# A change to a kernel

A Trainium2 kernel in raw Bass. Each change is traced through the code before it is run; then its result is given, and at the end why.

## The inputs

From the reference program:

~~~python
D_MODEL = 1024
BATCH = 1
SEQ = 256
DEPTH = 1
RET_HEADS = 4
RET_QK_DIM = 128
RET_V_DIM = 256
RET_CHUNK = 128
RET_QK_W = RET_HEADS * RET_QK_DIM
RET_V_W = RET_HEADS * RET_V_DIM
NA_HEADS = 8
NA_HEAD_DIM = 64
NA_W = NA_HEADS * NA_HEAD_DIM
GRID_W = 64
NA_WIN_ROWS = 8
NA_WIN_COLS = 16
NA_Q_BLOCK_COLS = 16
NA_K_BLOCK_COLS = 32
NA_REL_ROWS = 2 * NA_WIN_ROWS - 1
NA_REL_COLS = 2 * NA_WIN_COLS - 1
D_FF = 2816
RMS_EPS = 1e-6
ROPE_BASE = 10000.0
NEG_INF = -1e30
MIX_SPLITS = (RET_QK_W, RET_QK_W, RET_V_W, RET_V_W, NA_W, NA_W, NA_W, D_MODEL, D_MODEL)
MIX_IN_W = sum(MIX_SPLITS)
DEPTH_2 = 2
N_MIXERS = 2
N_A = (DEPTH_2 + 1) // 2
N_B = DEPTH_2 // 2
WIDTH = 3 * D_MODEL // 2
LRU_HEADS = 12
LRU_BLOCK = WIDTH // LRU_HEADS
CONV_A = 4
CONV_B = 3
LRU_C = 8.0
NORM_EPS = 1e-6
_drawn_inputs = setup_inputs
def setup_inputs(seed=0):
    out = dict(first_inputs(seed))
    for name, value in second_inputs(seed + 1).items():
        if name != "x":
            out[name + "_2"] = value
    return out
def setup_inputs(seed=0):
    import zlib
    import numpy as np
    out = dict(_drawn_inputs(seed))
    spreads = {}
    factors = {'na_rel_bias': 8.0,
     'ffn2_post_norm': 3.031,
     'norm_g_2': 3.491,
     'a_conv_b_2': 3.123,
     'a_gate_b_2': 8.0,
     'final_g_2': 2.836}
    for name, (base, spread) in spreads.items():
        noise = np.random.default_rng([zlib.crc32(name.encode()), seed]).standard_normal(out[name].shape)
        drawn = base * np.exp(spread * noise) if base else spread * noise
        out[name] = __import__('jax').numpy.asarray(drawn.astype(out[name].dtype))
    for name, factor in factors.items():
        out[name] = (out[name] * factor).astype(out[name].dtype)
    return out
~~~

## The kernel

This version passes the check below. Parts that the changes do not touch are left out, as marked.

~~~python
from contextlib import ExitStack
import numpy as np
import concourse.bass as bass
from concourse import mybir
F32 = mybir.dt.float32
F32R = mybir.dt.float32r
ALU = mybir.AluOpType
ACT = mybir.ActivationFunctionType
P = 128
S = 256
T = S // P
DM = 1024
KD = DM // P
FF = 2816
W2 = 1536
CH = W2 // P
RH, RQ, RV = 4, 128, 256
# ... lines 18 to 29 left out
UNIT = 512
GROUP = 4 * UNIT
RING = 6
STAGES = [("f1_in", 22), ("f1_out", 11), ("mix_in", 26), ("na_out", 2), ("ret_out", 4), ("mix_out", 4),
          ("f2_in", 22), ("f2_out", 11), ("a_in", 12), ("a_out", 6), ("b_in", 24), ("b_out", 6)]
NG = sum(n for _, n in STAGES)
FIRST_GROUP = {name: sum(n for _, n in STAGES[:i]) for i, (name, _) in enumerate(STAGES)}
GROUPS = dict(STAGES)
ACC_READERS = {"f1_in": "V" * 11, "f1_out": "V", "mix_in": "AVVVVVVVVAAAA", "na_out": "V", "mix_out": "V",
               "f2_in": "V" * 11, "f2_out": "V", "a_in": "AA", "a_out": "V", "b_in": "V" * 2, "b_out": "V"}
ACC_ORDER = "".join(ACC_READERS.values())
# ... lines 41 to 51 stand in the diff
TILES_BEFORE = {"f1_in": 0, "f2_in": TILES}
TURNS = (TILES + 1) // 2
QUADS = P // 32
MOVES = QUADS * QUADS
A_STRAIGHT, A_PAIRS = 4, 8
B_STRAIGHT, B_PAIRS = 4, 20
RELEASE = []
for _name, _n in STAGES:
    for _g in range(_n):
        if _name == "a_in" and _g >= A_STRAIGHT:
            RELEASE.append(("pair", _g - A_STRAIGHT + 1))
        elif _name == "b_in" and _g >= B_STRAIGHT:
# ... lines 64 to 75 left out
NEXT_GROUP = [FIRST_GROUP[name] for name in ("f1_in", "mix_in", "f2_in", "a_in", "b_in")] + [NG]
# ... lines 77 to 83 left out
def build(nc, first_in, weights, x_turned_in, x_in, gain0_in, gains, rot_in, colmask_in, dist_in, decay_in, lam_in, bias_in, gate_w_in,
          gate_b_in, conv_a_in, conv_ab_in, conv_b_in, out):
    with ExitStack() as ctx:
        base = nc.sbuf_base + (-nc.sbuf_base) % 32
        cursor = [base]
        def at(name, shape, dt, offset):
            return nc.alloc_sbuf_tensor_at(name, shape, dt, offset=offset)
# ... lines 91 to 96 left out
        def sem(name):
            return ctx.enter_context(nc.semaphore(name))
# ... lines 99 to 101 left out
        xT = sb("xT", [P, KD, 2, S], F32R)
# ... lines 103 to 108 left out
        gain0 = sb("gain0", [P, KD])
# ... lines 110 to 115 left out
        logit = sb("logit", [P, 2 * RH + CH])
        ls = [sb(f"ls{i}", [P, 2 * RH + CH]) for i in range(5)]
# ... lines 118 to 129 left out
        ret_sumsq = sb("ret_sumsq", [P, T, RH])
        ret_std = sb("ret_std", [P, T, RH])
        ret_rstd = sb("ret_rstd", [P, T, RH])
# ... lines 133 to 135 left out
        area = cursor[0] + (base - cursor[0]) % 1024
# ... lines 137 to 141 left out
        x_turned = at("x_turned", [P, KD // 2, 2, S], F32, temp_at)
# ... lines 143 to 146 left out
        turned = at("turned", [P, 2, 4, T, QUADS, 32], F32, area + 51200)
        hT_raw = at("hT_raw", [P, FF // P, T, QUADS, 32], F32, area + 22528)
        warm = at("warm", [P, P + 256], F32, area + 63488)
        nqT = at("nqT", [P, UNITS, P], F32, area)
        nkT = at("nkT", [P, NH // 2, S], F32, area + 8192)
# ... lines 152 to 159 stand in the diff
        ynaT_hi = at("ynaT_hi", [P, NH // 2, S], F32R, area + 12288)
        ynaT_lo = at("ynaT_lo", [P, NH // 2, S], F32R, temp_at + 4096)
        decay = at("decay", [P, RH, T, S], F32, area + 32768)
        decay_lo = at("decay_lo", [P, RH, T, S], F32R, area + 32768)
# ... lines 164 to 167 left out
        y_ret = at("y_ret", [P, T, RH * RV], F32, area + 40960)
        nv_b = [at(f"nv_b{b}", [P, NH * ND], F32, place)
                for b, place in enumerate((area + 49152, area + 51200, area + 64512, temp_at + 2048))]
        stage = at("stage", [P, T, 512], F32, area + 53248)
# ... lines 172 to 195 left out
        acc = ctx.enter_context(nc.psum_tensor("acc", [P, T, 2, UNIT], F32))
        aux = ctx.enter_context(nc.psum_tensor("aux", [P, 4, UNIT], F32))
# ... lines 198 to 212 left out
        bank_full = sem("bank_full")
        bank_hi = sem("bank_hi")
        bank_free = sem("bank_free")
        consts_in = sem("consts_in")
        x_landed = [sem(f"x_landed{t}") for t in range(T)]
        turned_landed = [sem(f"turned_landed{j}") for j in range(KD // 2)]
# ... lines 219 to 245 left out
        rot_done = sem("rot_done")
# ... lines 247 to 252 left out
        nv_spread = sem("nv_spread")
        nqk_copied = sem("nqk_copied")
        o_full = sem("o_full")
        y_hi = sem("y_hi")
        y_taken = sem("y_taken")
# ... lines 258 to 263 stand in the diff
        conv_head = sem("conv_head")
        g_full = sem("g_full")
        g_taken = sem("g_taken")
        iu_ready = sem("iu_ready")
        et_ready = sem("et_ready")
# ... lines 269 to 303 left out
        def _(sp):
# ... lines 305 to 320 left out
            for j in range(2, KD // 2):
                load_turned(j)
            for g in range(1, 3):
                for half, done in enumerate((part_landed[g - 1], landed[g])):
                    part = slice(half * GROUP // 2, (half + 1) * GROUP // 2)
                    sp.dma_start(raw[:, g, part], weights[g - 1][:, part]).then_inc(done, 16)
# ... lines 327 to 337 left out
            for h in range(2):
                sp.wait_ge(xn_ready, 2 * 2 * 5 + h + 1)
                part = slice(h * DM // 2, (h + 1) * DM // 2)
# ... lines 341 to 345 left out
        def _(pool):
# ... lines 347 to 360 left out
            for dst, src in ((colmask, colmask_in), (conv_a, conv_a_in), (conv_ab, conv_ab_in),
                             (conv_b, conv_b_in), (gate_b, gate_b_in), (rot, rot_in)):
                pool.dma_start(dst[:], src).then_inc(consts_in, 16)
            pool.dma_start(logit[:, 0:2 * RH], decay_in.partition_broadcast(P)).then_inc(consts_in, 16)
            pool.dma_start(logit[:, 2 * RH:], lam_in).then_inc(consts_in, 16)
# ... lines 366 to 371 left out
            def move_tiles(before):
                for p in range(TURNS):
                    chunks = 4 * p, min(4 * p + 4, FF // P)
                    n = chunks[1] - chunks[0]
                    pool.wait_ge(tile_turned, before + chunks[1] // 2)
                    for i in range(QUADS):
                        for q in range(QUADS):
                            quad = slice(32 * q, 32 * q + 32)
                            pool.dma_start(hT_raw[quad, chunks[0]:chunks[1], :, i, :].rearrange("p c t b -> p (c t) b"),
# ... lines 381 to 384 left out
            move_tiles(0)
            pool.wait_ge(bank_full, FIRST_FILL["t1"] + 4)
            pool.dma_start(dist[:], dist_in).then_inc(dist_in_s, 16)
            g.memset(nqT[64:128, :, 0:64], 0.0).then_inc(pad_set, 1)
# ... lines 389 to 394 stand in the diff
                    pool.wait_ge(consts_in, 16 * 8)
                if s >= 2:
                    pool.wait_ge(s_reduced, s - 1)
                g.tensor_tensor(bias_m[:, s % 2], bias_raw[:, s % 2],
# ... lines 399 to 402 left out
            mask_bias(1)
            for n in range(2 * T):
                t = n % T
                pool.wait_ge(acc_free_dve[t], ACC_ORDER[:FIRST_ACC["mix_in"] + (2, 5)[n // T]].count("V"))
# ... lines 407 to 416 stand in the diff
            pool.wait_ge(x_ready, 2 * 2 + 1)
            pool.dma_start(gate_w[:], gate_w_in).then_inc(gate_w_in_s, 16)
            pool.wait_ge(xn_ready, 16)
            load_gains(4, None, 7)
            def input_gates(chunks):
                for ch in chunks:
# ... lines 423 to 429 left out
        def _(act):
# ... lines 431 to 433 left out
            def round_group(g):
                act.wait_ge(landed[g % RING], 16 * (g // RING + 1))
                a.activation(w_hi[:, g % RING], raw[:, g % RING], ACT.Copy).then_inc(hi_done, 1)
# ... lines 437 to 440 left out
            def take_hi(stage_name, n, dst, bank, source=None, scale=1.0):
                act.wait_ge(bank_full, FIRST_FILL[stage_name] + n + 1)
                a.activation(dst, source if source is not None else aux[:, bank], ACT.Copy, scale=scale)\
                    .then_inc(bank_hi, 1)
            def norm(n, post, factor, stage_name):
# ... lines 446 to 462 left out
                def parts(t):
                    if n == 5:
                        return
                    for h in range(2):
                        take_hi(f"t{n}", 2 * t + h, xT_hi[:, 4 * h:4 * h + 4, t * P:(t + 1) * P], 2 * t + h,
                                source=aux[:, 2 * t + h].rearrange("p (c q) -> p c q", c=4))
# ... lines 469 to 483 left out
            def opening():
# ... lines 485 to 496 left out
                def round_unit(j):
                    act.wait_ge(unit_landed[j], 16)
                    part = slice(j * UNIT, (j + 1) * UNIT)
                    a.activation(w_hi[:, 0, part], raw[:, 0, part], ACT.Copy).then_inc(unit_hi, 1)
                def round_half(g, half):
                    part = slice(half * GROUP // 2, (half + 1) * GROUP // 2)
                    act.wait_ge(part_landed[g - 1] if g and half == 0 else landed[g], 16)
                    a.activation(w_hi[:, g, part], raw[:, g, part], ACT.Copy)\
# ... lines 505 to 524 left out
            def swiglu(which, normed):
# ... lines 526 to 539 left out
                def hidden_hi(j):
                    p = j // 2
                    act.wait_ge(tiles_moved[p % 2], 16 * MOVES * (before // TILES * TURNS // 2 + p // 2 + 1))
                    a.activation(hT_hi[:, 2 * j:2 * j + 2, :], hT_raw[:, 2 * j:2 * j + 2].rearrange("p c t i b -> p c (t i b)"),
                                 ACT.Copy).then_inc(tile_hi, 1)
# ... lines 545 to 585 left out
            def pair_hi(p):
# ... lines 587 to 589 left out
                for e in range(2):
                    i = a.activation(ynaT_hi[64 * e:64 * e + 64, p, :], aux[64 * e:64 * e + 64, 3, e * S:(e + 1) * S],
                                     ACT.Copy)
                i.then_inc(y_hi, 1)
            def ret_squares(h):
                act.wait_ge(bank_full, FIRST_FILL["rp"] + h + 1)
                for t in range(T):
                    i = a.activation(rot_b[:, t, 0:RV], aux[:, 0, t * RV:(t + 1) * RV], ACT.Square,
# ... lines 598 to 603 left out
            for c in range(13):
                for t in range(T):
# ... lines 606 to 608 left out
                    source = acc[:, t, par]
                    act.wait_ge(acc_full[t], c0 + c + 1)
                    if c == 0:
                        act_frees(t, a.activation(nv[:, t], source, ACT.Copy))
                    elif c in (2, 3):
                        for half in range(2):
                            a.activation(nqk_part[:, t, half], acc[:, t, half, S:2 * S], ACT.Copy,
                                         scale=ND ** -0.5 if c == 3 else 1.0).then_inc(nqk_copied, 1)
                    elif c in (5, 6):
                        a.activation(rv_hi[:, t, (c - 5) * 512:(c - 4) * 512], source, ACT.Copy).then_inc(rv_hi_done, 1)
                    elif c in (7, 8):
                        i = a.activation(y_ret[:, t, (c - 7) * 512:(c - 6) * 512], source, ACT.Tanh, scale=0.5)
                        i.then_inc(gate_ready[t], 1)
                    elif c >= 9:
                        dst, col = (m_ret, c - 9) if c < 11 else (m_na, c - 11)
                        act_frees(t, a.activation(dst[:, t, col * 512:(col + 1) * 512], source, ACT.Tanh, scale=0.5))
                    if 3 <= slot < 3 + RH:
# ... lines 626 to 633 left out
                    if 13 <= slot < 13 + RH:
                        h = slot - 13
                        act.wait_ge(bank_free, FIRST_FILL["rs"] + h + 1)
                        a.activation(decay_hi[h][:], decay[:, h], ACT.Copy).then_inc(decay_hi_done, 1)
                    if 18 <= slot < 22:
                        ret_squares(slot - 18)
# ... lines 640 to 651 stand in the diff
                    take_hi("merged", 2 * t + h, xT_hi[:, 4 * h:4 * h + 4, t * P:(t + 1) * P], 2 * t + h,
                            source=aux[:, 2 * t + h].rearrange("p (c q) -> p c q", c=4), scale=0.5)
                if t == 0:
                    round_to(FIRST_GROUP["mix_out"] + 4)
# ... lines 656 to 659 left out
            g0, c0, f0 = FIRST_GROUP["a_in"], FIRST_ACC["a_in"], FIRST_FILL["a_in"]
            def conv_start(f):
                if f < A_STRAIGHT:
                    act.wait_ge(bank_full, f0 + f + 1)
                else:
                    act.wait_ge(pair_full, f - A_STRAIGHT + 1)
                source = aux[:, f % 2] if f < A_STRAIGHT else pair_bank(f - A_STRAIGHT)
                for k in range(2):
                    ch = 2 * f + k
                    a.activation(u[:, ch], source[:, k * S:(k + 1) * S], ACT.Identity,
                                 bias=conv_ab[:, ch:ch + 1], scale=conv_a[:, ch, 3:4]).then_inc(conv_head, 1)
            def gates_of(ch):
                act.wait_ge(g_full, ch + 1)
                for k in range(2):
                    i = a.activation(ri[:, ch, k], aux[:, 2 + ch % 2, k * S:(k + 1) * S],
# ... lines 675 to 682 left out
            def gated_hi(n):
                act.wait_ge(yg_ready, n + 1)
                a.activation(yT_hi[:, 2 * n:2 * n + 2, :], yg[n].rearrange("p (c q) -> p c q", c=2), ACT.Copy)\
# ... lines 686 to 690 left out
            def stage_columns(c, t):
                act.wait_ge(acc_full[t], c0 + c + 1)
                act_frees(t, a.activation(a_stage[c][:, t], acc[:, t, c], ACT.Copy))
# ... lines 694 to 750 left out
            round_to(FIRST_GROUP["b_in"] + 1)
            load_sqrt()
            norm(*NORMS[4])
            g0, c0, f0 = FIRST_GROUP["b_in"], FIRST_ACC["b_in"], FIRST_FILL["b_in"]
            prods0 = ACC_ORDER[:c0].count("V")
            def b_gates(j, par, t):
# ... lines 757 to 759 left out
                a.activation(b_gate[:, t, P:2 * P], acc[:, t, par, 3 * P:4 * P], ACT.Copy).then_inc(gate_ready[t], 1)
            def b_hi(j, par):
                act.wait_ge(b_y_ready, 1 + j)
                dst = yT_hi[:, j, :] if isinstance(j, int) else yT_hi[:, bass.ds(j, 1), :].rearrange("p a q -> p (a q)")
                a.activation(dst, b_y[:, par], ACT.Copy).then_inc(bank_hi, 1)
            def b_second_parts(n):
                for half in range(2):
                    act.wait_ge(b_half_full, 2 * n + half + 1)
                    a.activation(b_parts[:, n % 2, half], acc[:, n % 2, half, S:2 * S], ACT.Copy)\
# ... lines 769 to 813 left out
        def _(dve):
# ... lines 815 to 817 left out
            def low_group(g, slot):
                dve.wait_ge(hi_done, g + 1)
                v.tensor_tensor(w_lo[:, slot], raw[:, slot], w_hi[:, slot].bitcast(F32), ALU.subtract)\
# ... lines 821 to 825 left out
            def low_half(g, half):
                assert split[0] == g
                slot, part = g % RING, slice(half * GROUP // 2, (half + 1) * GROUP // 2)
# ... lines 829 to 832 left out
                i = v.tensor_tensor(w_lo[:, slot, part], raw[:, slot, part], w_hi[:, slot, part].bitcast(F32),
                                    ALU.subtract)
# ... lines 835 to 839 left out
            def take_lo(stage_name, q, dst, hi, source, scale=None):
                dve.wait_ge(bank_hi, FIRST_SPLIT[stage_name] + q + 1)
                if scale is None:
                    i = v.tensor_tensor(dst, source, hi.bitcast(F32), ALU.subtract)
                else:
                    i = v.scalar_tensor_tensor(dst, source, scale, hi.bitcast(F32), ALU.mult, ALU.subtract)
                i.then_inc(bank_free, 1)
            def norm(n, post, factor, stage_name):
                posts = {1: 0, 2: 1, 3: 2}
                after = NEXT_GROUP[n]
                for t in range(T):
# ... lines 851 to 872 left out
                    for h in range(2):
                        part = slice(h * 512, (h + 1) * 512)
                        v.scalar_tensor_tensor(tmp[:, t, part], x[:, t, part], rstd[:, 2 + t:3 + t],
                                               gain_pre[:, part], ALU.mult, ALU.mult).then_inc(xn_ready, 1)
                    if n < 5:
                        for h in range(2):
                            cols = slice(t * P, (t + 1) * P)
                            take_lo(f"t{n}", 2 * t + h, xT_lo[:, 4 * h:4 * h + 4, cols],
                                    xT_hi[:, 4 * h:4 * h + 4, cols],
                                    aux[:, 2 * t + h].rearrange("p (c q) -> p c q", c=4))
                    if t == 0:
                        low_to(after + 3)
            def opening():
                def x_lo(j):
                    for e in range(2):
# ... lines 888 to 892 left out
                        i = v.scalar_tensor_tensor(xT_lo[:, k, :], x_turned[:, j, e], gain0[:, k:k + 1],
                                                   xT_hi[:, k, :].bitcast(F32), ALU.mult, ALU.subtract)
                    i.then_inc(xn_ready, 1)
                def low_unit(j):
                    dve.wait_ge(unit_hi, j + 1)
                    part = slice(j * UNIT, (j + 1) * UNIT)
                    v.tensor_tensor(w_lo[:, 0, part], raw[:, 0, part], w_hi[:, 0, part].bitcast(F32), ALU.subtract)\
# ... lines 900 to 926 left out
            def log_rates():
# ... lines 928 to 938 left out
                step(v.tensor_scalar(lrate[:], log_gamma[:, 2 * RH:], 8.0, None, ALU.mult))
                step(v.tensor_scalar(lrate_half[:], log_gamma[:, 2 * RH:], 4.0, None, ALU.mult))
                step(v.tensor_scalar(gate_b[:, :, 1], gate_b[:, :, 1], 0.5, None, ALU.mult))
            def swiglu(which):
# ... lines 943 to 951 left out
                def turn_tile(j):
# ... lines 953 to 955 left out
                    if p >= 2 and j % 2 == 0:
                        dve.wait_ge(tiles_moved[p % 2], 16 * MOVES * (before // TILES * TURNS // 2 + p // 2))
                    v.transpose(turned[:, p % 2, j % 2 * 2:j % 2 * 2 + 2].rearrange("p c t q b -> p (c t q b)"),
                                prod[:, j % 2].rearrange("p c t n -> p (c t n)")).then_inc(tile_turned, 1)
                def hidden_lo(j):
                    chunks = slice(2 * j, 2 * j + 2)
                    dve.wait_ge(tile_hi, before + j + 1)
                    v.tensor_tensor(hT_lo[:, chunks, :], hT_raw[:, chunks].rearrange("p c t i b -> p c (t i b)"),
                                    hT_hi[:, chunks, :].bitcast(F32), ALU.subtract).then_inc(tile_lo, 1)
# ... lines 965 to 1005 left out
            def copy_fill(name, n, copies):
                dve.wait_ge(bank_full, FIRST_FILL[name] + n + 1)
                for k, (dst, src) in enumerate(copies):
                    i = v.tensor_copy(dst, src)
                i.then_inc(bank_free, 1)
            def heads_of(bank):
                return aux[:, bank].rearrange("p (c q) -> p c q", c=4)
            def rotate(t, par, n):
                source = acc[:, t, par].rearrange("p (h s i) -> p h s i", h=RH, s=2)
                turned = rot_b[:, t].rearrange("p (h s i) -> p h s i", h=RH, s=2)
                v.tensor_tensor(stage[:, t].rearrange("p (a i) -> p a i", a=2 * RH),
                                acc[:, t, par].rearrange("p (a i) -> p a i", a=2 * RH),
                                rot[:, t, 0:1].to_broadcast([P, 2 * RH, 64]), ALU.mult)
                v.tensor_tensor(turned[:, :, 0], source[:, :, 1], rot[:, t, 2:3].to_broadcast([P, RH, 64]), ALU.mult)
                i = v.tensor_tensor(turned[:, :, 1], source[:, :, 0], rot[:, t, 1:2].to_broadcast([P, RH, 64]),
                                    ALU.mult)
                i.then_inc(acc_free_dve[t], 1)
            for c in range(13):
                for t in range(T):
                    par, slot = c % 2, 2 * c + t
                    if 2 <= slot < 2 + RH:
                        dve.wait_ge(dist_in_s, 16)
                        for h in (slot - 2,):
                            step(v.tensor_scalar(decay[:, h], dist[:, 0], log_gamma[:, h:h + 1], None, ALU.mult))
                            v.scalar_tensor_tensor(decay[:, h].rearrange("p a q -> p (a q)"),
                                                   dist[:, 1].rearrange("p a q -> p (a q)"),
                                                   log_gamma[:, RH + h:RH + h + 1],
# ... lines 1033 to 1038 left out
                        v.tensor_scalar(prob[:, n % 2], prob[:, n % 2], prob_rec[:, n:n + 1], None, ALU.mult)\
                            .then_inc(p_scaled, 1)
                    if slot == 2:
                        dve.wait_ge(acc_full[t], c0 + c + 1)
                        rotate(t, par, 0)
# ... lines 1044 to 1051 stand in the diff
                            dve.wait_ge(pad_set, 2)
                        for half in range(2):
                            p = 2 * t + half
                            dve.wait_ge(nqk_copied, p + 1)
                            queries = nqT[:, NB * p:NB * (p + 1)].rearrange("p b (e r c) -> p e r b c", e=2, r=GR)
                            for e in range(2):
                                rows = slice(64 * e, 64 * e + 64)
# ... lines 1059 to 1070 left out
                    if c in (5, 6):
                        part = slice((c - 5) * 512, (c - 4) * 512)
                        dve.wait_ge(rv_hi_done, 2 * (c - 5) + t + 1)
                        v.tensor_tensor(rv_lo[:, t, part], acc[:, t, par], rv_hi[:, t, part].bitcast(F32), ALU.subtract)\
                            .then_inc(acc_free_dve[t], 1)
                    if c in (7, 8):
                        dve.wait_ge(gate_ready[t], GATES_MIX + c - 6)
                        part = y_ret[:, t, (c - 7) * 512:(c - 6) * 512]
                        v.scalar_tensor_tensor(part, part, 1.0, acc[:, t, par], ALU.add, ALU.mult)\
                            .then_inc(acc_free_dve[t], 1)
# ... lines 1081 to 1089 stand in the diff
                        if s - 1 >= 2:
                            dve.wait_ge(o_full, s - 2)
                        v.tensor_copy(probT[:, (s - 1) % 2], aux[:, 2, 0:P]).then_inc(pT_copied, 1)
                    if 0 <= s < UNITS:
# ... lines 1094 to 1097 left out
                        v.tensor_tensor_reduce(out=neg_s[:, s % 2], in0=aux[:, 1, 0:P],
# ... lines 1099 to 1101 left out
                    if 12 <= slot < 16:
                        h = slot - 12
                        dve.wait_ge(bank_full, FIRST_FILL["rs"] + h + 1)
                        if h == 0:
                            dve.wait_ge(decay_done, RH)
                        flat = decay[:, h].rearrange("p a q -> p (a q)")
                        v.scalar_tensor_tensor(flat, aux[:, 0], RQ ** -0.5, flat, ALU.mult, ALU.mult)\
                            .then_inc(bank_free, 1)
                    if 14 <= slot < 14 + RH:
                        h = slot - 14
                        dve.wait_ge(decay_hi_done, h + 1)
                        v.tensor_tensor(decay_lo[:, h], decay[:, h], decay_hi[h][:].bitcast(F32), ALU.subtract)\
                            .then_inc(decay_lo_done, 1)
                    if 0 <= s - 2 < UNITS and (s - 2) % NB == NB - 1:
                        p = (s - 2) // NB
                        dve.wait_ge(y_hi, p + 1)
                        for e in range(2):
                            rows, cols = slice(64 * e, 64 * e + 64), slice(e * S, (e + 1) * S)
                            i = v.tensor_tensor(ynaT_lo[rows, p, :], aux[rows, 3, cols],
                                                ynaT_hi[rows, p, :].bitcast(F32), ALU.subtract)
                        i.then_inc(y_taken, 1)
                    if 18 <= slot < 22:
                        h = slot - 18
                        dve.wait_ge(ret_sq, h + 1)
                        for tt in range(T):
                            part = y_ret[:, tt, h * RV:(h + 1) * RV]
                            i = v.tensor_tensor(part, part, aux[:, 0, tt * RV:(tt + 1) * RV], ALU.mult)
                        i.then_inc(bank_free, 1)
                        if h == RH - 1:
                            dve.wait_ge(bank_free, FIRST_FILL["rp"] + RH)
                    if slot == 22:
                        dve.wait_ge(ret_std_s, 1)
                        step(v.reciprocal(ret_rstd[:], ret_std[:]))
                        for tt in range(T):
                            for h in range(RH):
# ... lines 1137 to 1150 stand in the diff
                v.scalar_tensor_tensor(m_na[:, t], m_na[:, t], 1.0, acc[:, t].rearrange("p h n -> p (h n)"),
                                       ALU.add, ALU.mult).then_inc(acc_free_dve[t], 1)
            for t in range(T):
                dve.wait_ge(acc_free_dve[t], ACC_ORDER[:FIRST_ACC["na_out"] + 1].count("V"))
# ... lines 1155 to 1157 left out
                for h in range(2):
                    part = slice(h * 512, (h + 1) * 512)
                    step(v.scalar_tensor_tensor(m_ret[:, t, part], m_ret[:, t, part], 1.0, aux[:, 2 * t + h],
# ... lines 1161 to 1167 left out
                for h in range(2):
                    cols, chunks = slice(t * P, (t + 1) * P), slice(4 * h, 4 * h + 4)
                    take_lo("merged", 2 * t + h, xT_lo[:, chunks, cols], xT_hi[:, chunks, cols], heads_of(2 * t + h),
# ... lines 1171 to 1174 left out
            g0, c0, f0 = FIRST_GROUP["a_in"], FIRST_ACC["a_in"], FIRST_FILL["a_in"]
            def conv_rest(f):
                dve.wait_ge(conv_head, 2 * f + 2)
                source = aux[:, f % 2] if f < A_STRAIGHT else pair_bank(f - A_STRAIGHT)
                for lag in (1, 2, 3):
                    for k in range(2):
                        ch = 2 * f + k
                        i = v.scalar_tensor_tensor(u[:, ch, lag:], source[:, k * S:(k + 1) * S - lag],
# ... lines 1183 to 1185 left out
                i.then_inc(bank_free if f < A_STRAIGHT else pair_taken, 1)
            def with_rate(m):
                four = slice(4 * m, 4 * m + 4)
# ... lines 1189 to 1192 left out
            def scans(m):
                four = slice(4 * m, 4 * m + 4)
# ... lines 1195 to 1209 left out
            def gated_lo(n):
                dve.wait_ge(bank_hi, FIRST_SPLIT["gate"] + n + 1)
                v.tensor_tensor(yT_lo[:, 2 * n:2 * n + 2].rearrange("p c q -> p (c q)"), yg[n],
                                yT_hi[:, 2 * n:2 * n + 2].rearrange("p c q -> p (c q)").bitcast(F32), ALU.subtract)\
# ... lines 1214 to 1260 left out
            low_to(FIRST_GROUP["b_in"] + 1)
            norm(*NORMS[4])
            g0, c0, f0, q0 = FIRST_GROUP["b_in"], FIRST_ACC["b_in"], FIRST_FILL["b_in"], FIRST_SPLIT["b_in"]
            gate0 = GATES_F2 + TILES
            def b_products(j, par, t):
                dve.wait_ge(gate_ready[t], j * 2 + (gate0 + 2))
                if not (isinstance(j, int) and j < 2):
                    dve.wait_ge(bank_full, f0 - 1 + j)
# ... lines 1269 to 1274 left out
            def b_short_conv(j, par):
                dve.wait_ge(bank_full, f0 + 1 + j)
                if not (isinstance(j, int) and j == 0):
                    dve.wait_ge(b_y_ready, j)
                p = aux[:, par, S:2 * S]
# ... lines 1280 to 1282 left out
                v.tensor_tensor(b_y[:, par], aux[:, par, 0:S], b_conv[:], ALU.mult).then_inc(b_y_ready, 1)
            def b_lo(j, par):
                dve.wait_ge(bank_hi, q0 + 1 + j)
                one = (slice(j, j + 1) if isinstance(j, int) else bass.ds(j, 1))
                v.tensor_tensor(yT_lo[:, one, :].rearrange("p a q -> p (a q)"), b_y[:, par],
                                yT_hi[:, one, :].rearrange("p a q -> p (a q)").bitcast(F32), ALU.subtract)\
                    .then_inc(bank_free, 1)
# ... lines 1290 to 1338 left out
            def final_norm():
# ... lines 1340 to 1346 left out
                for h in range(2):
                    part = slice(h * DM // 2, (h + 1) * DM // 2)
                    v.scalar_tensor_tensor(tmp[:, 0, part], x[:, 0, part], rstd[:, 2:3], gain_pre[:, part],
                                           ALU.mult, ALU.mult).then_inc(xn_ready, 1)
                for h in range(2):
                    part = slice(h * DM // 2, (h + 1) * DM // 2)
# ... lines 1353 to 1372 left out
        def _(pe):
            m = nc.tensor
            def product(dst, hi, lo, k, t, slot, unit, first, last):
                cols = slice(t * P, (t + 1) * P)
                w = slice(unit * UNIT, (unit + 1) * UNIT)
                m.matmul(dst, hi[:, k, cols], w_hi[:, slot, w], start=first, stop=False)
                m.matmul(dst, hi[:, k, cols], w_lo[:, slot, w], start=False, stop=False)
                return m.matmul(dst, lo[:, k, cols], w_hi[:, slot, w], start=False, stop=last)
# ... lines 1381 to 1383 left out
            def opening():
                def products(xT, w, g, t, units):
                    column, half = divmod(g, 2)
                    for unit in units:
                        k = 4 * half + unit
                        i = m.matmul(acc[:, t, column], xT[:, k, t * P:(t + 1) * P], w[:, g, unit * UNIT:(unit + 1) * UNIT],
                                     start=k == 0 and xT is xT_hi and w is w_hi,
                                     stop=k == KD - 1 and w is w_lo)
# ... lines 1392 to 1447 left out
            def wait_operand(fills):
                pe.wait_ge(bank_free, fills)
            def out_tile(st, n, t, hi, lo, chunks, target, done, between=None):
# ... lines 1451 to 1453 left out
                for kk in range(2):
# ... lines 1455 to 1457 left out
                    for half in range(2):
                        i = product(target(t, half), hi, lo, k, t, g % RING, 2 * kk + half, k == 0, k == chunks - 1)
                if n == chunks // 2 - 1:
                    i.then_inc(*done(t))
# ... lines 1462 to 1465 left out
            def last_by_halves(st, block, hi, lo, chunks):
                for half in range(2):
                    for n in block:
                        slot = (FIRST_GROUP[st] + n) % RING
                        for kk in range(2):
                            k = 2 * n + kk
                            i = product(acc[:, 1, half], hi, lo, k, 1, slot, 2 * kk + half, k == 0, k == chunks - 1)
                    i.then_inc(acc_full[1] if half else half_full, 1)
            def norm_transposes(n):
                def run(t):
                    for h in range(2):
                        pe.wait_ge(xn_ready, 4 * n + 2 * t + h + 1)
                        if FIRST_FILL[f"t{n}"]:
                            pe.wait_ge(bank_free, FIRST_FILL[f"t{n}"])
                        for c in range(4):
                            i = m.transpose(aux[:, 2 * t + h, c * P:(c + 1) * P],
                                            tmp[:, t, (4 * h + c) * P:(4 * h + c + 1) * P], ident[:])
                        i.then_inc(bank_full, 1)
                return run
            def out_stage(st, hi, lo, chunks, wait_chunk=lambda n: None, after_first=lambda: None, norm=None,
                          last=3, free=lambda t: None):
                groups = chunks // 2
                blocks = [(0, 1)] + [(n,) for n in range(2, groups - last)] + [tuple(range(groups - last, groups))]
                for block in blocks:
                    for t in range(T):
# ... lines 1491 to 1493 left out
                        if st == "b_out" and t == 1 and block[-1] == groups - 1:
                            last_by_halves(st, block, hi, lo, chunks)
                            continue
                        for n in block:
# ... lines 1498 to 1500 left out
                            out_tile(st, n, t, hi, lo, chunks, acc_target, lambda t: (acc_full[t], 1),
# ... lines 1502 to 1504 left out
            def first_columns(n, st, in_last=None):
                run = norm_transposes(n)
                g0 = FIRST_GROUP[st]
                def operand(t):
                    return lambda half: wait_operand(FIRST_FILL[f"t{n}"] + 2 * t + half + 1)
# ... lines 1510 to 1531 left out
            def transposes(bank, source, n_free):
                pe.wait_ge(bank_free, n_free)
                for c in range(4):
                    i = m.transpose(aux[:, bank, c * P:(c + 1) * P], source[:, c * P:(c + 1) * P], ident[:])
                i.then_inc(bank_full, 1)
            def pair_group(c, t):
                g = g0 + 2 * c + t
                pe.wait_ge(lo_done, g + 1)
                for half in range(2):
                    dst = acc[:, t, half]
                    for k in range(KD):
                        w = slice(2 * P * k + P * half, 2 * P * k + P * (half + 1))
                        m.matmul(dst, w_hi[:, g % RING, w], xT[:, k].rearrange("p a q -> p (a q)"),
                                 start=k == 0, stop=False)
                        i = m.matmul(dst[:, 0:S], w_lo[:, g % RING, w], xT[:, k, 0], start=False, stop=k == KD - 1)
                i.then_inc(acc_full[t], 1)
            def scores(s):
# ... lines 1549 to 1556 left out
                m.matmul(aux[:, 1, 0:P].rearrange("p (r c) -> p r c", r=GR), nqT[:, s], keys,
                         start=True, stop=True).then_inc(s_full, 1)
            def prob_transposes(s):
# ... lines 1560 to 1562 left out
                m.transpose(aux[:, 2, 0:P], prob[:, s % 2], ident[:]).then_inc(pT_full, 1)
            def attend(s):
                p, b = s // NB, s % NB
                pe.wait_ge(pT_copied, s + 1)
                if s == 0:
                    pe.wait_ge(nv_spread, 16 * NB * GR)
                elif b == 0:
                    pe.wait_ge(y_taken, p)
                tokens = aux[:, 3].rearrange("p (a c) -> p a c", c=GW)[:, :, b * QB:(b + 1) * QB]
# ... lines 1572 to 1585 stand in the diff
                    i.then_inc(bank_full, 1)
                if 18 <= slot < 22:
                    h = slot - 18
                    pe.wait_ge(bank_free, FIRST_FILL["rp"] + h)
                    if h == 0:
# ... lines 1591 to 1593 left out
                    cols = slice(h * RV, (h + 1) * RV)
                    for t in range(T):
                        dst, q = aux[:, 0, t * RV:(t + 1) * RV], slice(t * P, (t + 1) * P)
                        for k in range(T):
                            m.matmul(dst, decay_hi[h][:, k, q], rv_hi[:, k, cols], start=k == 0, stop=False)
                            m.matmul(dst, decay_lo[:, h, k, q], rv_hi[:, k, cols], start=False, stop=False)
                            i = m.matmul(dst, decay_hi[h][:, k, q], rv_lo[:, k, cols], start=False, stop=k == T - 1)
                    i.then_inc(bank_full, 1)
                s = slot - FIRST_UNIT
                if 0 <= s < 16:
                    scores(s)
                if 0 <= s - 1 < 16:
# ... lines 1606 to 1617 stand in the diff
                    wait_acc_free(pe, t, c0 + c)
                    pair_group(c, t)
                    extras(2 * c + t)
            for c in range(4, 13):
# ... lines 1622 to 1631 left out
            def aux_target(t, half):
                return aux[:, 2 * t + half]
            def merged_transposes(t):
                for h in range(2):
                    pe.wait_ge(merged_ready, 2 * t + h + 1)
                    bank = 2 * t + h
                    for c in range(4):
# ... lines 1639 to 1646 stand in the diff
                        merged_transposes(0)
            for t in range(T):
                wait_acc_free(pe, t, FIRST_ACC["mix_out"])
                for n in range(4):
                    pe.wait_ge(bank_free, FIRST_FILL["merged"] + 2 * t + n // 2 + 1)
                    out_tile("mix_out", n, t, xT_hi, xT_lo, KD, acc_target, lambda t: (acc_full[t], 1),
# ... lines 1653 to 1656 left out
            g0, c0, f0 = FIRST_GROUP["a_in"], FIRST_ACC["a_in"], FIRST_FILL["a_in"]
            n_act = ACC_ORDER[:c0].count("A")
            def staged_transposes(c):
                for t in range(T):
                    pe.wait_ge(acc_free_act[t], n_act + c + 1)
                for f in (2 * c, 2 * c + 1):
                    pe.wait_ge(bank_free, f0 + max(0, f - 1))
                    for j in range(2):
                        for t in range(T):
                            col = (2 * (f % 2) + j) * P
                            i = m.transpose(aux[:, f % 2, j * S + t * P:j * S + (t + 1) * P],
                                            a_stage[c][:, t, col:col + P], ident[:])
                    i.then_inc(bank_full, 1)
            def lru_gates(ch):
                if ch < 8:
                    pe.wait_ge(bank_free, f0 + ch // 2 + 1)
# ... lines 1673 to 1678 left out
                for k in range(2):
                    i = m.matmul(aux[:, 2 + ch % 2, k * S:(k + 1) * S], gate_w[:, ch, k], u[:, ch], start=True, stop=True)
                i.then_inc(g_full, 1)
            def pair_product(b, half):
# ... lines 1683 to 1689 left out
                dst, slot = pair_bank(b)[:, half * S:(half + 1) * S], g % RING
                for k in range(KD):
                    w = slice(2 * P * k + P * half, 2 * P * k + P * (half + 1))
                    m.matmul(dst, w_hi[:, slot, w], xT_hi[:, k, :], start=k == 0, stop=False)
                    m.matmul(dst, w_hi[:, slot, w], xT_lo[:, k, :], start=False, stop=False)
                    i = m.matmul(dst, w_lo[:, slot, w], xT_hi[:, k, :], start=False, stop=k == KD - 1)
# ... lines 1696 to 1710 left out
            g0, c0, f0 = FIRST_GROUP["b_in"], FIRST_ACC["b_in"], FIRST_FILL["b_in"]
            n_dve = ACC_ORDER[:c0].count("V")
            def b_transposes(j, par):
                for t in range(T):
                    pe.wait_ge(acc_free_dve[t], n_dve + 1 + j)
                if isinstance(j, int) and j < 2:
                    pe.wait_ge(bank_free, f0)
                else:
                    pe.wait_ge(b_y_ready, j - 1)
                for k in range(2):
                    for t in range(T):
                        i = m.transpose(aux[:, par, k * S + t * P:k * S + (t + 1) * P],
                                        b_prod[:, par, t, k * P:(k + 1) * P], ident[:])
                i.then_inc(bank_full, 1)
            def b_pair(n):
# ... lines 1726 to 1731 left out
                for half in range(2):
                    dst = acc[:, n % 2, half]
                    for k in range(KD):
                        w = slice(2 * P * k + P * half, 2 * P * k + P * (half + 1))
                        m.matmul(dst, w_hi[:, g % RING, w], xT[:, k].rearrange("p a q -> p (a q)"),
                                 start=k == 0, stop=False)
                        i = m.matmul(dst[:, 0:S], w_lo[:, g % RING, w], xT[:, k, 0], start=False, stop=k == KD - 1)
                    i.then_inc(b_half_full, 1)
            first_columns(4, "b_in")
# ... lines 1741 to 1745 left out
            out_stage("b_out", yT_hi, yT_lo, CH, lambda n: pe.wait_ge(bank_free, f0 + 2 * n + 2),
                      free=lambda t: pe.wait_ge(b_summed, B_PAIRS - 1 + t))
def _stream(inputs):
    def columns(w, order):
        w = w.reshape(KD, P, -1)[:, :, order]
        w = w.reshape(2, 4, P, order.shape[0], UNIT).transpose(3, 0, 2, 1, 4)
        return w.reshape(-1, P, GROUP)
    def pairs(w, order):
        w = w.reshape(KD, P, -1)[:, :, order]
# ... lines 1755 to 1761 left out
    mix_starts = {"rq": 0, "rk": 512, "rv": 1024, "rg": 2048, "nq": 3072, "nk": 3584, "nv": 4096,
                  "gr": 4608, "gn": 5632}
    mix = np.array([np.arange(mix_starts[n] + 512 * c, mix_starts[n] + 512 * (c + 1))
                    for n, c in (("nv", 0), ("rq", 0), ("rk", 0), ("rv", 0), ("rv", 1),
# ... lines 1766 to 1788 left out
def kernel(**inputs):
# ... lines 1790 to 1805 left out
    arrays = {
        "first_in": stream[0].reshape(P, 4, UNIT).transpose(1, 0, 2),
        "weights": stream[1:],
        "x_turned_in": a["x"][0].T.reshape(KD // 2, 2, P, S).transpose(0, 2, 1, 3).reshape(KD // 2, P, 2 * S),
        "x_in": a["x"][0],
        "gain0_in": a["ffn1_pre_norm"].reshape(KD, P).T,
# ... lines 1812 to 1834 left out
~~~

## The check

Each version is built for the chip and then run in the instruction-level simulator with its race detector on. The run must end, and the outputs must be finite and agree with the reference within bounds. A version can fail by a data race, a semaphore race, a deadlock, NaN or inf, wrong values, a read of memory that it has not written, or a refusal by the build. The simulator fills memory that was never written with NaN and refuses most reads of bytes that still belong to an earlier tile.

## Change 1, to the kernel above

~~~diff
--- before.py
+++ after.py
@@ -41,11 +41,11 @@
 FIRST_ACC = {}
 for _name in ACC_READERS:
     FIRST_ACC[_name] = sum(len(v) for k, v in ACC_READERS.items() if k in FIRST_ACC)
-FILL_COUNTS = [("t1", 4), ("rq", 2), ("rk", 2), ("rs", 4), ("rp", 4),
-               ("yret", 4), ("merged", 4), ("t2", 4), ("t3", 4),
+FILL_COUNTS = [("t1", 4), ("rk", 2), ("rs", 4), ("rp", 4),
+               ("merged", 4), ("t2", 4), ("t3", 4),
                ("a_in", 4), ("t4", 4), ("b_in", 12)]
 FIRST_FILL = {name: sum(n for _, n in FILL_COUNTS[:i]) for i, (name, _) in enumerate(FILL_COUNTS)}
-SPLIT_COUNTS = [("t1", 4), ("yret", 4), ("merged", 4), ("t2", 4), ("t3", 4), ("gate", 6), ("t4", 4), ("b_in", 12)]
+SPLIT_COUNTS = [("t1", 4), ("merged", 4), ("t2", 4), ("t3", 4), ("gate", 6), ("t4", 4), ("b_in", 12)]
 FIRST_SPLIT = {name: sum(n for _, n in SPLIT_COUNTS[:i]) for i, (name, _) in enumerate(SPLIT_COUNTS)}
 WARM = 4
 TILES = 11
@@ -152,8 +152,12 @@
         nv = at("nv", [P, T, NH * ND], F32, area + 12288)
         yretT_hi = at("yretT_hi", [P, KD, S], F32R, area)
         yretT_lo = at("yretT_lo", [P, KD, S], F32R, area + 24576)
+        yr_turned = at("yr_turned", [P, KD, T, QUADS, 32], F32, area + 53248)
+        yr_moved = at("yr_moved", [P, KD, T, QUADS, 32], F32, area + 24576)
         rqT = at("rqT", [P, RH, S], F32, area + 16384)
         rkT = at("rkT", [P, RH, S], F32, area + 20480)
+        rq_turned = at("rq_turned", [P, RH, T, QUADS, 32], F32, area + 20480)
+        rq_moved = at("rq_moved", [P, RH, T, QUADS, 32], F32, area + 16384)
         m_ret = at("m_ret", [P, T, DM], F32, area + 16384)
         rv_hi = at("rv_hi", [P, T, RH * RV], F32R, area + 24576)
         rv_lo = at("rv_lo", [P, T, RH * RV], F32R, gains_at)
@@ -258,6 +262,9 @@
         ret_sq = sem("ret_sq")
         ret_std_s = sem("ret_std_s")
         y_ret_ready = sem("y_ret_ready")
+        rq_tiles_turned, rq_landed = sem("rq_tiles_turned"), sem("rq_landed")
+        yr_tiles_turned, yr_landed = sem("yr_tiles_turned"), sem("yr_landed")
+        yr_hi, yr_lo = sem("yr_hi"), sem("yr_lo")
         ret_acc_full = sem("ret_acc_full")
         merged_ready = sem("merged_ready")
         gate_w_in_s = sem("gate_w_in_s")
@@ -389,6 +396,12 @@
             pool.wait_ge(pad_set, 1)
             g.memset(nqT[0:64, :, 64:128], 0.0).then_inc(pad_set, 1)
             pool.wait_ge(pad_set, 2)
+            def move_blocks(dst, src, done):
+                for i in range(QUADS):
+                    for q in range(QUADS):
+                        pool.dma_start(dst[32 * q:32 * q + 32, :, :, i, :].rearrange("p c t b -> p (c t) b"),
+                                       src[32 * i:32 * i + 32, :, :, q, :].rearrange("p c t b -> p (c t) b"))\
+                            .then_inc(done, 16)
             def mask_bias(s):
                 pool.wait_ge(bias_in_s[s % 2], 16 * (s // 2 + 1))
                 if s == 0:
@@ -407,10 +420,15 @@
                 g.tensor_tensor(stage[:, t], stage[:, t], rot_b[:, t], ALU.add).then_inc(rot_done, 1)
                 if n:
                     mask_bias(n + 1)
+                if n == 1:
+                    pool.wait_ge(rq_tiles_turned, T)
+                    move_blocks(rq_moved, rq_turned, rq_landed)
             for s in range(2 * T + 1, UNITS):
                 mask_bias(s)
             pool.wait_ge(bank_full, FIRST_FILL["rp"] + RH)
             load_gains(2, 3, 4)
+            pool.wait_ge(yr_tiles_turned, T)
+            move_blocks(yr_moved, yr_turned, yr_landed)
             pool.wait_ge(xn_ready, 12)
             load_gains(3, 5, 6)
             move_tiles(TILES)
@@ -640,12 +658,10 @@
                     if slot == 22:
                         a.activation(ret_std[:], ret_sumsq[:], ACT.Sqrt, bias=eps4[:], scale=4.0 / RV)\
                             .then_inc(ret_std_s, 1)
-                    if slot in (24, 25):
-                        tt = slot - 24
-                        for h in range(2):
-                            bank = h
-                            take_hi("yret", 2 * tt + h, yretT_hi[:, 4 * h:4 * h + 4, tt * P:(tt + 1) * P], bank,
-                                    source=aux[:, bank].rearrange("p (c q) -> p c q", c=4))
+            act.wait_ge(yr_landed, 16 * MOVES)
+            for t in range(T):
+                a.activation(yretT_hi[:, :, t * P:(t + 1) * P], yr_moved[:, :, t].rearrange("p c i b -> p c (i b)"),
+                             ACT.Copy).then_inc(yr_hi, 1)
             round_to(FIRST_GROUP["mix_out"] + 1)
             for t in range(T):
                 for h in range(2):
@@ -1044,8 +1060,6 @@
                     low_to(g0 + 2 * c + 4 + t)
                     if slot in (3, 8, 9):
                         dve.wait_ge(acc_full[t], c0 + c + 1)
-                        if c == 4:
-                            dve.wait_ge(bank_full, FIRST_FILL["rq"] + t + 1)
                         rotate(t, par, T * (c // 4) + t)
                     if c == 2:
                         if t == 0:
@@ -1081,9 +1095,14 @@
                         if c == 8 and t == 1:
                             for tt in range(T):
                                 dve.wait_ge(acc_free_dve[tt], ACC_ORDER[:c0 + c + 1].count("V"))
-                    if slot in (6, 7, 10, 11):
-                        name, dst = ("rq", rqT) if slot < 10 else ("rk", rkT)
-                        copy_fill(name, t, [(dst[:, :, t * P:(t + 1) * P], heads_of(0))])
+                    if slot in (4, 5):
+                        dve.wait_ge(rot_done, t + 1)
+                        v.transpose(rq_turned[:, :, t].rearrange("p c q b -> p c (q b)"),
+                                    stage[:, t].rearrange("p (c n) -> p c n", c=RH)).then_inc(rq_tiles_turned, 1)
+                    if slot in (10, 11):
+                        if t == 0:
+                            dve.wait_ge(rq_landed, 16 * MOVES)
+                        copy_fill("rk", t, [(rkT[:, :, t * P:(t + 1) * P], heads_of(0))])
                     s = slot - FIRST_UNIT
                     if 0 <= s - 1 < UNITS:
                         dve.wait_ge(pT_full, s)
@@ -1137,14 +1156,16 @@
                                 part = y_ret[:, tt, h * RV:(h + 1) * RV]
                                 i = v.tensor_scalar(part, part, ret_rstd[:, tt, h:h + 1], None, ALU.mult)
                             i.then_inc(y_ret_ready, 1)
-                    if slot in (24, 25):
-                        tt = slot - 24
-                        cols = slice(tt * P, (tt + 1) * P)
-                        for h in range(2):
-                            chunks = slice(4 * h, 4 * h + 4)
-                            take_lo("yret", 2 * tt + h, yretT_lo[:, chunks, cols], yretT_hi[:, chunks, cols],
-                                    heads_of(h))
+                        for tt in range(T):
+                            dve.wait_ge(y_ret_ready, tt + 1)
+                            v.transpose(yr_turned[:, :, tt].rearrange("p c q b -> p c (q b)"),
+                                        y_ret[:, tt].rearrange("p (c n) -> p c n", c=KD)).then_inc(yr_tiles_turned, 1)
             low_to(FIRST_GROUP["ret_out"] + 4)
+            for t in range(T):
+                dve.wait_ge(yr_hi, t + 1)
+                cols = slice(t * P, (t + 1) * P)
+                v.tensor_tensor(yretT_lo[:, :, cols], yr_moved[:, :, t].rearrange("p c i b -> p c (i b)"),
+                                yretT_hi[:, :, cols].bitcast(F32), ALU.subtract).then_inc(yr_lo, 1)
             for t in range(T):
                 dve.wait_ge(acc_full[t], FIRST_ACC["na_out"] + 1)
                 dve.wait_ge(acc_free_act[t], ACC_ORDER[:FIRST_ACC["na_out"]].count("A"))
@@ -1572,14 +1593,15 @@
                 m.matmul(tokens, nv_b[b][:, p * P:(p + 1) * P], probT[:, s % 2].rearrange("p (a c) -> p a c", c=QB),
                          start=True, stop=True).then_inc(o_full, 1)
             def extras(slot):
-                if slot in (6, 7, 10, 11):
+                if slot in (10, 11):
                     t = slot % 2
-                    n = slot - 6 if slot < 10 else slot - 8
-                    pe.wait_ge(rot_done, n + 1)
-                    transposes(0, stage[:, t], FIRST_FILL["rq"] + n)
+                    pe.wait_ge(rot_done, T + t + 1)
+                    transposes(0, stage[:, t], FIRST_FILL["rk"] + t)
                 if 12 <= slot < 16:
                     h = slot - 12
                     pe.wait_ge(bank_free, FIRST_FILL["rs"] + h)
+                    if h == 0:
+                        pe.wait_ge(rq_landed, 16 * MOVES)
                     for k in range(T):
                         i = m.matmul(aux[:, 0, k * S:(k + 1) * S], rkT[:, h, k * P:(k + 1) * P], rqT[:, h, :],
                                      start=True, stop=True)
@@ -1606,12 +1628,6 @@
                     prob_transposes(s - 1)
                 if 0 <= s - 2 < 16:
                     attend(s - 2)
-                if slot in (24, 25):
-                    t = slot - 24
-                    pe.wait_ge(y_ret_ready, t + 1)
-                    for h in range(2):
-                        transposes(h, y_ret[:, t, h * 512:(h + 1) * 512],
-                                   FIRST_FILL["yret"] + 2 * t)
             first_columns(1, "mix_in")
             for c in (2, 3):
                 for t in range(T):
@@ -1639,8 +1655,8 @@
                         i = m.transpose(aux[:, bank, c * P:(c + 1) * P],
                                         m_ret[:, t, (4 * h + c) * P:(4 * h + c + 1) * P], ident[:])
                     i.then_inc(bank_full, 1)
-            pe.wait_ge(bank_free, FIRST_FILL["yret"] + 4)
             for t in range(T):
+                pe.wait_ge(yr_lo, t + 1)
                 for n in range(4):
                     out_tile("ret_out", n, t, yretT_hi, yretT_lo, KD, aux_target, lambda t: (ret_acc_full, 1))
                     if t == 1 and n == 1:
~~~

### Trace

1. Hunks in order.
- Counts: "rq" and "yret" leave FILL_COUNTS, "yret" leaves SPLIT_COUNTS.
- Aliases: `yr_turned` (area+53248), `yr_moved` (area+24576), `rq_turned` (area+20480, on `rkT`), `rq_moved` (area+16384, on `rqT`).
- Six new semaphores.
- Pool: `move_blocks`, 16 DMAs, once for rq after n == 1 and once for yr after `load_gains(2, 3, 4)`.
- ACT: `take_hi("yret")` becomes two copies from `yr_moved` into `yretT_hi`.
- DVE: the c == 4 wait on `bank_full` goes.
- DVE: transposes of `stage` at slots 4, 5; `copy_fill` for rk only.
- DVE: transposes of `y_ret` at slot 22; `yretT_lo` formed from `yr_moved`.
- PE: rq transposes go; `rq_landed` wait at h == 0.
- PE: yret transposes go.
- PE: `ret_out` waits `yr_lo`.

2. Counts. New FIRST_FILL: t1 0, rk 4, rs 6, rp 10, merged 14, t2 18. PE fills: 4 + 2 + 4 + 4 = 14 before merged. DVE frees match: 4 `take_lo`, 2 `copy_fill`, 4 rs, 4 rp. FIRST_SPLIT["merged"] = 4, and no yret `take_hi` remains. Both landing semaphores reach 16 × 16 = 256 = `16 * MOVES`. The totals agree.

3. Shapes and legality. `stage[:, t]` is 512 values as [p, 4, 128]; `rq_turned[:, :, t]` is [p, 4, 128] with step 256. The Trainium skill, "VectorE: DVE Perf Modes", states that the VectorE transpose turns each 32×32 block alone, SBUF to SBUF. So `turned[32i+a, c, t, q, b]` = `stage[32i+b, t, 128c+32q+a]`. The DMA sets `dst[32q+a, c, t, i, b]` to that value: partition is the feature, column 128t+32i+b is the token. That is the layout `rqT[:, h, :]` expects. `(c t)` merges since the c step 256 is twice the t step 128. The DMAs are fp32 to fp32 inside SBUF, partitions from dim 0. Whether the builder accepts a strided transpose output is not printed.

4. Does the rq chain deadlock? DVE rotates at slot 2 (t 0) and slot 3 (t 1). Pool n = 0, 1 waits `acc_free_dve[t]` ≥ `ACC_ORDER[:FIRST_ACC["mix_in"] + 2].count("V")`: 12 earlier V plus one = 13, met by those rotates. `rot_done` becomes 1, 2. Before the n = 1 add Pool runs `mask_bias(1)`, which needs no `s_reduced`. DVE slots 4, 5 then pass `rot_done` ≥ 1, 2. At n = 1 Pool runs `mask_bias(2)`, waiting `s_reduced` ≥ 1, before the moves. FIRST_UNIT is left out. That wait already stood before the rk adds that PE slot 10 needs, so score 0 is reduced before slot 10, and DVE's first new wait on the moves is at slot 10. No cycle forms.

5. `stage` overwritten too early? The removed `dve.wait_ge(bank_full, FIRST_FILL["rq"] + t + 1)` held the slot 8, 9 rotates behind the readers of `stage[:, t]`. The reader is now the DVE transpose at slot 4 + t, and the writer is the later DVE `rotate`. No wait on `rq_tiles_turned` stands on DVE before slot 8. The Trainium skill, "PSUM — Partial Sum Buffer", states that the VectorE queue is strict FIFO. The warning on the vector page concerns read after write; this pair is write after read, with all DVE work of slots 5 to 7 between. Slot 8 also waits `acc_full[0]` for c = 4, and `low_to` lines are left out. Whether another wait covers the pair is not traced here; on queue order alone it stays a possible race.

6. `rkT` over `rq_turned`: `copy_fill("rk")` at slot 10 follows `dve.wait_ge(rq_landed, 16 * MOVES)`, so all DMA reads are done. PE reads `rqT` after the same full count. `m_ret` (16384 to 24576) is written at c ≥ 9, after the rs products, as before. PE reads those bytes under the name `rqT`, while the only writer is now `rq_moved`; in raw Bass both are fixed-address aliases, and all 4096 bytes are covered by the 16 DMAs. Among the earlier users of 16384 to 24576, `hT_raw` starts at 22528 and its readers end in f1, before the rotate chain.

7. `yr_turned` spans 53248 to 61440 (8 × 2 × 4 × 32 × 4 = 8192 bytes). `stage` covers 53248 to 57344; its last readers are PE slots 10, 11, seen by DVE through `bank_full` in `copy_fill`. `nv_b[1]` ends at 53248 and `nv_b[2]` starts at 64512, so neither overlaps. What lies in 57344 to 61440 is in lines 164 to 195, left out. The reads of `y_ret[:, tt]` follow `dve.wait_ge(y_ret_ready, tt + 1)`, which covers the last writer of each tt.

8. `yr_moved` spans 24576 to 32768, the bytes of `rv_hi`. PE reads `rv_hi` in the rp products; Pool waits `bank_full` ≥ 14 first. DVE's `rv_lo` reads precede them. The in-place `yretT_lo[:, :, cols]` has c step 256 floats and offset 128t, equal to `yr_moved[:, :, t]`, element on element. It waits `yr_hi` ≥ t + 1, which follows `yr_landed`. ACT's read for t = 1 touches other columns than DVE's write for t = 0. Closed by `yr_hi`.

9. `yretT_hi` at area to area+8192 lies on `nqT` (16 × 128 × 4 = 8192 bytes), read by PE `scores(s)`. The old write followed PE fills at slots 24, 25. The new one waits `yr_landed`, which follows DVE slot 22, and stands after ACT's whole loop. ACT's last trips wait `acc_full[t]` for c = 12, slots 24 and 25. `attend(15)` needs FIRST_UNIT + 17 ≤ 25, so `scores(15)` is at slot 23 or earlier, ahead of the c = 12 products. The Trainium skill, "TensorE: Matmul & The Clock Gate", states that matmuls complete in program order. So the `acc_full` wait covers every score.

10. PSUM. The removed `pe.wait_ge(bank_free, FIRST_FILL["yret"] + 4)` guarded `ret_out`, which writes `aux[:, 2 * t + half]`. The new guard is `yr_lo` ≥ t + 1, incremented by DVE after its whole loop. Last readers: bank 0 by rp (DVE waits `bank_free` ≥ 14, after `ret_sq`), bank 1 by the reduce, bank 2 by the `probT` copy, bank 3 by `ynaT_lo` after `y_hi`. All are DVE instructions ahead of the `yr_lo` one in the FIFO queue, or ACT reads that DVE waited on. The old guard was likewise a DVE increment, and the new one is later.

11. End deadlock? DVE runs `low_to(ret_out + 4)`, then waits `yr_hi`. ACT does the yr copies before `round_to(mix_out + 1)`. `low_to` needs `hi_done` up to mix_out; the copies need only `yr_landed`, from DVE slot 22, so ACT is not held by DVE's later position. DVE waiting in `low_to` on ACT's rounding resolves once ACT passes the copies; ring release of slots for ret_out groups needs na_out products only, with six slots and lines left out. Pool's `load_gains(2, 3, 4)` body is not printed.

12. No certain fault was found. The riskiest accesses are the slot 8 rewrite of `stage` and the `yretT_hi` write over `nqT`, closed by `act.wait_ge(acc_full[t], c0 + c + 1)`. The forecast is a pass, with a data race as the likeliest alternative.

Verdict before the run: it passes the check (chance of passing: 62 in 100).

### Result

The version read memory that it had not written, or went out of bounds.

~~~text
RuntimeError: Attempt to read data for sbuf tensor rqT_104 (id: 61) accessed memory that's potentially conflicting with
  - rq_moved_107 (line 90, 
~~~

## Trying a fix

The message says that a read through `rqT` (the message's `rqT_104`, id 61) meets bytes held by `rq_moved` (`rq_moved_107`); it is cut after "line 90, ". Both names start at area + 16384 and span 4 × 256 × 4 = 4096 bytes. The change removed `rqT`'s `copy_fill` and made Pool's 16 DMAs write `rq_moved`, yet PE's score product at slots 12 to 15 still reads `rqT[:, h, :]`. The `rq_landed` wait orders that read, but does not change whose bytes they are. Step 6 took the shared address as enough. The repair must read under the name that was written; at the PE read one view does this, without reshaping the DMA destinations. `yr_moved`, `yretT_hi` and `yretT_lo` are each read under the name that wrote them.

~~~diff
--- before.py
+++ after.py
@@ -1604,5 +1604,6 @@
                         pe.wait_ge(rq_landed, 16 * MOVES)
                     for k in range(T):
-                        i = m.matmul(aux[:, 0, k * S:(k + 1) * S], rkT[:, h, k * P:(k + 1) * P], rqT[:, h, :],
+                        i = m.matmul(aux[:, 0, k * S:(k + 1) * S], rkT[:, h, k * P:(k + 1) * P],
+                                     rq_moved[:, h].rearrange("p t i b -> p (t i b)"),
                                      start=True, stop=True)
                     i.then_inc(bank_full, 1)
~~~

`rq_moved[:, h]` holds T × QUADS × 32 = 256 contiguous values in token order, the same operand under its writer's name, after the full `rq_landed` count. No count or space changes. The second half of the change has not been shown to run: `yr_turned` reaches 61440, over bytes whose users are left out, and `yretT_lo` replaces `yr_moved` in strided halves while the other half is still to be read. A pass is somewhat more likely than not. Chance of passing: 66 in 100.

The patched version passed the check.

The run confirms that the refused read was the score product's `rqT[:, h, :]`. The patch only quiets the check: `rq_moved[:, h]` names the same addresses under the same waits. It gives up nothing of the change; the allocation `rqT` has no printed user left. The patched version was not run on a chip. The forecast's "over bytes whose users are left out" is wrong in part: the printed `turned` covers area + 51200 to 59392.

## Why change 1 failed

The rule comes from the check: most reads of bytes that still belong to another tensor are refused. Before the change, `copy_fill` wrote `rqT` under its own name, which kept the product's read legal.

On the printed code, only the checker has cause to object to this read. The layouts coincide, and the Trainium skill, "DMA: Bandwidth & Descriptors", states that the data has landed once the full increment has arrived.

The trace in hindsight. Step 6 reached the place and dismissed it: "in raw Bass both are fixed-address aliases, and all 4096 bytes are covered". It assumed that equal addresses and full coverage satisfy the simulator, although `at("rq_moved", ...)` allocates a tensor of its own. Comparing the two new paths would have shown the gap: `yr_moved` is read as `yr_moved`, whereas `rqT` has no writer left. Step 12 then omitted this read from its risks.

The counts in steps 2, 4, 7 and 9 recount correctly. Step 7 was wrong, however, to say that what lies in 57344 to 61440 is left out: the printed `turned` takes 2 × 4 × 2 × 4 × 32 × 4 = 8192 bytes from area + 51200 and overlaps `yr_turned`. The patched version keeps that overlap, and the check did not report it. Step 11 was wrong to say that the ring slots of the ret_out groups need na_out products only: with `RING = 6` the four ret_out groups take the slots of the last four mix_in groups, and the first mix_out group takes that of the first na_out group. The pair of step 5, the `stage` rewrites at slots 8 and 9, has no wait on `rq_tiles_turned` in the patched version either, but step 5 overlooked that PE waits `acc_free_dve[0]` for c = 3 ahead of its c = 4 product, and DVE's `acc_full[0]` wait at slot 8 follows that product. The check did not report it; on a chip it is not run.

To carry over. When a change replaces the writer of a tensor by writes through a second fixed-address allocation on the same bytes, check for every remaining reader that the last write to the bytes it reads was made under the reader's tensor name. If it was made under another name, expect the simulator to refuse most such reads even though addresses and waits are right.
